# Filler matmuls on the tensor engine through the work-bank ring, with the modulation-row banks re-placed

A Trainium2 kernel in raw Bass, reviewed for correctness before it was run.

## The reference

~~~python
import math
import jax
import jax.numpy as jnp
from jax import lax
import numpy as np
D_MODEL = 1024
BATCH = 1
SEQ = 256
DEPTH = 2
GRID_W = 64
CTX_LEN = 256
N_BRANCH = 4
BR_W = 512
A_HEADS = 4
A_DQK = 64
A_DV = 2 * A_DQK
A_QBLOCK = 128
ROPE_BASE = 10000.0
HY_W = BR_W
HY_ORDER = 2
HY_SHORT = 3
HY_BANDS = 16
HY_EMB = 1 + 2 * HY_BANDS
HY_HID = 64
HY_MIN_DECAY = math.log(1e-2) / 1.5
HY_MAX_DECAY = math.log(1e-2) / 0.3
FN_W = BR_W
FN_GROUPS = 4
DN_HEADS = 4
DN_DK = 128
DN_DV = 128
DN_SHORT = 3
DN_CHUNK = 64
D_FF = 4 * D_MODEL
EPS = 1e-6
OFF_AQ = 0
OFF_AK = OFF_AQ + A_HEADS * 2 * A_DQK
OFF_AV = OFF_AK + A_HEADS * 2 * A_DQK
OFF_HY = OFF_AV + A_HEADS * A_DV
OFF_FN = OFF_HY + (HY_ORDER + 1) * HY_W
OFF_DN = OFF_FN + FN_W
OFF_DZ = OFF_DN + DN_HEADS * (2 * DN_DK + DN_DV)
OFF_DA = OFF_DZ + DN_HEADS * DN_DV
OFF_DB = OFF_DA + 2 * DN_HEADS
N_IN = OFF_DB + 2 * DN_HEADS
kernel_name = 'hybrid_diffattn_hyena_fnet_gdn_dit'
F32 = jnp.float32
def rmsnorm(x, w):
    xf = x.astype(F32)
    y = xf * lax.rsqrt(jnp.mean(xf * xf, axis=-1, keepdims=True) + EPS)
    return (y * w.astype(F32)).astype(x.dtype)
def l2norm(x):
    return x * lax.rsqrt(jnp.sum(x * x, axis=-1, keepdims=True) + EPS)
def centred_conv(u, w):
    k = w.shape[0]
    r = k // 2
    length = u.shape[1]
    up = jnp.pad(u, ((0, 0), (r, r), (0, 0)))
    out = up[:, 0:length] * w[0]
    for i in range(1, k):
        out = out + up[:, i:i + length] * w[i]
    return out
def axial_rope_tables(length):
    rows = length // GRID_W
    row = jnp.repeat(jnp.arange(rows, dtype=F32), GRID_W)
    col = jnp.tile(jnp.arange(GRID_W, dtype=F32), rows)
    n_freq = A_DQK // 4
    inv = ROPE_BASE ** (-jnp.arange(n_freq, dtype=F32) / n_freq)
    ang = jnp.stack([row[:, None] * inv, col[:, None] * inv], axis=1)
    return jnp.cos(ang), jnp.sin(ang)
def apply_axial_rope(x, cos, sin):
    sh = x.shape
    xr = x.astype(F32).reshape(sh[:-1] + (2, 2, A_DQK // 4))
    xa, xb = xr[..., 0, :], xr[..., 1, :]
    cs, sn = cos[:, None, None], sin[:, None, None]
    out = jnp.stack([xa * cs - xb * sn, xb * cs + xa * sn], axis=-2)
    return out.reshape(sh).astype(x.dtype)
def diff_softmax(q, k, v, lam):
    s = jnp.einsum('bhqcd,bhkcd->bhcqk', q.astype(F32), k.astype(F32)) * (A_DQK ** -0.5)
    p = jax.nn.softmax(s, axis=-1)
    a = p[:, :, 0] - lam * p[:, :, 1]
    return jnp.einsum('bhqk,bhkv->bhqv', a, v.astype(F32))
def diff_attention_branch(p, pc, qk_gain, lam_vec, subln_w, lambda_init, need_ctx):
    def split_heads(pp):
        b_, l_, _ = pp.shape
        q = pp[..., OFF_AQ:OFF_AK].reshape(b_, l_, A_HEADS, 2, A_DQK)
        k = pp[..., OFF_AK:OFF_AV].reshape(b_, l_, A_HEADS, 2, A_DQK)
        v = pp[..., OFF_AV:OFF_HY].reshape(b_, l_, A_HEADS, A_DV)
        return rmsnorm(q, qk_gain[0]), rmsnorm(k, qk_gain[1]), v
    b, l = p.shape[:2]
    q, k, v = split_heads(p)
    qc, kc, vc = split_heads(pc)
    cos, sin = axial_rope_tables(l)
    q = apply_axial_rope(q, cos, sin)
    k = apply_axial_rope(k, cos, sin)
    lf = lam_vec.astype(F32)
    lam = jnp.exp(jnp.sum(lf[0] * lf[1])) - jnp.exp(jnp.sum(lf[2] * lf[3])) + lambda_init
    kc_t = kc.transpose(0, 2, 1, 3, 4)
    vc_t = vc.transpose(0, 2, 1, 3)
    k_all = jnp.concatenate([kc_t, k.transpose(0, 2, 1, 3, 4)], axis=2)
    v_all = jnp.concatenate([vc_t, v.transpose(0, 2, 1, 3)], axis=2)
    n_blk = l // A_QBLOCK
    qb = q.reshape(b, n_blk, A_QBLOCK, A_HEADS, 2, A_DQK).transpose(1, 0, 3, 2, 4, 5)
    o = lax.map(lambda blk: diff_softmax(blk, k_all, v_all, lam), qb)
    o = o.transpose(1, 0, 3, 2, 4).reshape(b, l, A_HEADS, A_DV)
    def finish(oo):
        b_, l_ = oo.shape[:2]
        y = rmsnorm(oo, subln_w) * (1.0 - lambda_init)
        return y.reshape(b_, l_, A_HEADS * A_DV).astype(p.dtype)
    y = finish(o)
    yc = None
    if need_ctx:
        oc = diff_softmax(qc.transpose(0, 2, 1, 3, 4), kc_t, vc_t, lam).transpose(0, 2, 1, 3)
        yc = finish(oc)
    return y, yc
def hyena_filter_spectra(length, w1, b1, freq, w2, b2, w3):
    t = jnp.linspace(0.0, 1.0, length, dtype=F32)[:, None]
    w = 2.0 * math.pi * jnp.arange(length, dtype=F32)[:, None] / length
    bands = jnp.linspace(1e-4, HY_BANDS - 1, HY_BANDS, dtype=F32)[None]
    feats = jnp.concatenate([t, jnp.cos(bands * w), -jnp.sin(bands * w)], axis=-1)
    hdn = jnp.sin(freq[0].astype(F32) * (feats @ w1.astype(F32) + b1.astype(F32)))
    hdn = jnp.sin(freq[1].astype(F32) * (hdn @ w2.astype(F32) + b2.astype(F32)))
    h = (hdn @ w3.astype(F32)).reshape(length, HY_ORDER, 2, HY_W)
    deltas = jnp.abs(jnp.linspace(HY_MIN_DECAY, HY_MAX_DECAY, HY_W, dtype=F32))
    h = h * jnp.exp(-t[:, :, None, None] * deltas)
    taps = jnp.concatenate([h[:, :, 0], jnp.zeros((1, HY_ORDER, HY_W), F32), h[:0:-1, :, 1]], axis=0)
    taps = taps / jnp.sum(jnp.abs(taps), axis=0, keepdims=True)
    return jnp.fft.rfft(taps, n=2 * length, axis=0)
def long_conv(z, kf, bias):
    length = z.shape[1]
    zf = jnp.fft.rfft(z, n=2 * length, axis=1)
    return jnp.fft.irfft(zf * kf, n=2 * length, axis=1)[:, :length] + bias * z
def hyena_branch(pp, conv_w, w1, b1, freq, w2, b2, w3, bias):
    length = pp.shape[1]
    u = centred_conv(pp[..., OFF_HY:OFF_FN], conv_w).astype(F32)
    parts = jnp.split(u, HY_ORDER + 1, axis=-1)
    kf = hyena_filter_spectra(length, w1, b1, freq, w2, b2, w3)
    z = parts[-1]
    for n in range(HY_ORDER):
        z = parts[n] * long_conv(z, kf[:, n], bias[n].astype(F32))
    return z.astype(pp.dtype)
def fourier_branch(pp):
    b, l, _ = pp.shape
    u = pp[..., OFF_FN:OFF_DN].astype(F32).reshape(b, l, FN_GROUPS, FN_W // FN_GROUPS)
    y = jnp.fft.fft2(u, axes=(1, 3), norm='ortho').real
    return y.reshape(b, l, FN_W).astype(pp.dtype)
def gated_delta_chunked(q, k, v, g, beta, s0):
    b, h, l, dk = q.shape
    dv = v.shape[-1]
    cs = DN_CHUNK
    n = l // cs
    q = (q * dk ** -0.5).reshape(b, h, n, cs, dk)
    k = k.reshape(b, h, n, cs, dk)
    v = v.reshape(b, h, n, cs, dv)
    beta = beta.reshape(b, h, n, cs)
    gc = jnp.cumsum(g.reshape(b, h, n, cs), axis=-1)
    idx = jnp.arange(cs)
    incl = idx[:, None] >= idx[None, :]
    strict = idx[:, None] > idx[None, :]
    diff = gc[..., :, None] - gc[..., None, :]
    decay = jnp.where(incl, jnp.exp(jnp.where(incl, diff, 0.0)), 0.0)
    kb = k * beta[..., None]
    a_mat = jnp.where(strict, jnp.einsum('bhncd,bhnsd->bhncs', kb, k) * decay, 0.0)
    eye = jnp.eye(cs, dtype=q.dtype)
    t_mat = lax.linalg.triangular_solve(a_mat + eye, jnp.broadcast_to(eye, a_mat.shape),
                                        left_side=True, lower=True, unit_diagonal=True)
    u_c = t_mat @ (v * beta[..., None])
    w_c = t_mat @ (kb * jnp.exp(gc)[..., None])
    intra = jnp.where(incl, jnp.einsum('bhncd,bhnsd->bhncs', q, k) * decay, 0.0)
    q_dec = q * jnp.exp(gc)[..., None]
    k_dec = k * jnp.exp(gc[..., -1:] - gc)[..., None]
    g_last = jnp.exp(gc[..., -1])
    xs = (jnp.moveaxis(u_c, 2, 0), jnp.moveaxis(w_c, 2, 0), jnp.moveaxis(intra, 2, 0),
          jnp.moveaxis(q_dec, 2, 0), jnp.moveaxis(k_dec, 2, 0), jnp.moveaxis(g_last, 2, 0))
    def step(s, inp):
        u_i, w_i, a_i, qd_i, kd_i, gl_i = inp
        v_new = u_i - jnp.einsum('bhck,bhkv->bhcv', w_i, s)
        o_i = jnp.einsum('bhck,bhkv->bhcv', qd_i, s) + jnp.einsum('bhcs,bhsv->bhcv', a_i, v_new)
        s = s * gl_i[..., None, None] + jnp.einsum('bhck,bhcv->bhkv', kd_i, v_new)
        return s, o_i
    s_fin, o = lax.scan(step, s0, xs)
    o = jnp.moveaxis(o, 0, 2).reshape(b, h, l, dv)
    return o, s_fin
def _flip(t, rev):
    return jnp.flip(t, axis=2) if rev else t
def deltanet_branch(p, pc, conv_w, a_log, dt_bias, norm_w, need_ctx):
    def prep(pp):
        b_, l_, _ = pp.shape
        qkv = jax.nn.silu(centred_conv(pp[..., OFF_DN:OFF_DZ], conv_w).astype(F32))
        q, k, v = jnp.split(qkv, [DN_HEADS * DN_DK, 2 * DN_HEADS * DN_DK], axis=-1)
        q = l2norm(q.reshape(b_, l_, DN_HEADS, DN_DK)).transpose(0, 2, 1, 3)
        k = l2norm(k.reshape(b_, l_, DN_HEADS, DN_DK)).transpose(0, 2, 1, 3)
        v = v.reshape(b_, l_, DN_HEADS, DN_DV).transpose(0, 2, 1, 3)
        a = pp[..., OFF_DA:OFF_DB].astype(F32).reshape(b_, l_, 2, DN_HEADS)
        bt = pp[..., OFF_DB:N_IN].astype(F32).reshape(b_, l_, 2, DN_HEADS)
        g = -jnp.exp(a_log.astype(F32)) * jax.nn.softplus(a + dt_bias.astype(F32))
        return q, k, v, g.transpose(2, 0, 3, 1), jax.nn.sigmoid(bt).transpose(2, 0, 3, 1)
    def finish(o, pp):
        b_, l_ = pp.shape[:2]
        z = pp[..., OFF_DZ:OFF_DA].astype(F32).reshape(b_, l_, DN_HEADS, DN_DV)
        y = rmsnorm(o.transpose(0, 2, 1, 3), norm_w) * jax.nn.silu(z)
        return y.reshape(b_, l_, DN_HEADS * DN_DV).astype(pp.dtype)
    qx, kx, vx, gx, bx = prep(p)
    qc, kc, vc, gcc, bcc = prep(pc)
    s0 = jnp.zeros((p.shape[0], DN_HEADS, DN_DK, DN_DV), F32)
    ox = jnp.zeros_like(vx)
    oc = jnp.zeros_like(vc)
    for d in range(2):
        rev = d == 1
        o_c, s_c = gated_delta_chunked(_flip(qc, rev), _flip(kc, rev), _flip(vc, rev),
                                       _flip(gcc[d], rev), _flip(bcc[d], rev), s0)
        o_x, _ = gated_delta_chunked(_flip(qx, rev), _flip(kx, rev), _flip(vx, rev),
                                     _flip(gx[d], rev), _flip(bx[d], rev), s_c)
        ox = ox + _flip(o_x, rev)
        oc = oc + _flip(o_c, rev)
    y = finish(ox, p)
    yc = finish(oc, pc) if need_ctx else None
    return y, yc
def merge_branches(h, ys, w_gate, w_branch, w_o):
    acc = jax.nn.sigmoid(h @ w_gate[0]) * (ys[0] @ w_branch[0])
    for n in range(1, N_BRANCH):
        acc = acc + jax.nn.sigmoid(h @ w_gate[n]) * (ys[n] @ w_branch[n])
    return acc @ w_o
def sq_relu_mlp(h, w1, w2):
    return jnp.square(jax.nn.relu(h @ w1)) @ w2
def setup_inputs(seed: int = 0) -> dict:
    key = jax.random.key(seed)
    ks = jax.random.split(key, 32)
    def nrm(k, shape, scale):
        return jax.random.normal(k, shape, F32) * scale
    L = DEPTH
    dt = jnp.exp(jax.random.uniform(ks[22], (L, 2, DN_HEADS), F32, math.log(1e-3), math.log(1e-1)))
    return {
        'x': nrm(ks[0], (BATCH, SEQ, D_MODEL), 1.0),
        'c': nrm(ks[1], (BATCH, D_MODEL), 1.0),
        'ctx': nrm(ks[2], (BATCH, CTX_LEN, D_MODEL), 1.0),
        'c_ctx': nrm(ks[3], (D_MODEL,), 1.0),
        'w_ada': nrm(ks[4], (L, D_MODEL, 6 * D_MODEL), D_MODEL ** -0.5),
        'b_ada': nrm(ks[5], (L, 6 * D_MODEL), 0.02),
        'norm1': 1.0 + nrm(ks[6], (L, D_MODEL), 0.02),
        'norm2': 1.0 + nrm(ks[7], (L, D_MODEL), 0.02),
        'w_in': nrm(ks[8], (L, D_MODEL, N_IN), D_MODEL ** -0.5),
        'attn_qk_gain': 1.0 + nrm(ks[9], (L, 2, A_DQK), 0.02),
        'attn_lambda': nrm(ks[10], (L, 4, A_DQK), 0.1),
        'attn_subln': 1.0 + nrm(ks[11], (L, A_DV), 0.02),
        'hy_conv': nrm(ks[12], (L, HY_SHORT, (HY_ORDER + 1) * HY_W), HY_SHORT ** -0.5),
        'hy_w1': nrm(ks[13], (L, HY_EMB, HY_HID), HY_EMB ** -0.5),
        'hy_b1': nrm(ks[14], (L, HY_HID), 0.1),
        'hy_freq': 1.0 + nrm(ks[15], (L, 2, HY_HID), 0.05),
        'hy_w2': nrm(ks[16], (L, HY_HID, HY_HID), HY_HID ** -0.5),
        'hy_b2': nrm(ks[17], (L, HY_HID), 0.1),
        'hy_w3': nrm(ks[18], (L, HY_HID, HY_ORDER * 2 * HY_W), HY_HID ** -0.5),
        'hy_bias': nrm(ks[19], (L, HY_ORDER, HY_W), 0.1),
        'dn_conv': nrm(ks[20], (L, DN_SHORT, DN_HEADS * (2 * DN_DK + DN_DV)), DN_SHORT ** -0.5),
        'dn_a_log': jnp.log(jax.random.uniform(ks[21], (L, 2, DN_HEADS), F32, 1.0, 16.0)),
        'dn_dt_bias': dt + jnp.log(-jnp.expm1(-dt)),
        'dn_norm': 1.0 + nrm(ks[23], (L, DN_DV), 0.02),
        'w_gate': nrm(ks[24], (L, N_BRANCH, D_MODEL, D_MODEL), D_MODEL ** -0.5),
        'w_branch': nrm(ks[25], (L, N_BRANCH, BR_W, D_MODEL), BR_W ** -0.5),
        'w_o': nrm(ks[26], (L, D_MODEL, D_MODEL), D_MODEL ** -0.5),
        'w_mlp1': nrm(ks[27], (L, D_MODEL, D_FF), D_MODEL ** -0.5),
        'w_mlp2': nrm(ks[28], (L, D_FF, D_MODEL), D_FF ** -0.5),
    }
def reference(x, c, ctx, c_ctx, w_ada, b_ada, norm1, norm2, w_in, attn_qk_gain, attn_lambda,
              attn_subln, hy_conv, hy_w1, hy_b1, hy_freq, hy_w2, hy_b2, hy_w3, hy_bias,
              dn_conv, dn_a_log, dn_dt_bias, dn_norm, w_gate, w_branch, w_o, w_mlp1, w_mlp2):
    xc = ctx
    for li in range(DEPTH):
        need_ctx = li < DEPTH - 1
        lambda_init = 0.8 - 0.6 * math.exp(-0.3 * li)
        mod = (jax.nn.silu(c) @ w_ada[li] + b_ada[li])[:, None, :]
        mod_c = (jax.nn.silu(c_ctx) @ w_ada[li] + b_ada[li])[None, None, :]
        sh1, sc1, g1, sh2, sc2, g2 = jnp.split(mod, 6, axis=-1)
        sh1c, sc1c, g1c, sh2c, sc2c, g2c = jnp.split(mod_c, 6, axis=-1)
        h = rmsnorm(x, norm1[li]) * (1.0 + sc1) + sh1
        hc = rmsnorm(xc, norm1[li]) * (1.0 + sc1c) + sh1c
        p = h @ w_in[li]
        pc = hc @ w_in[li]
        ya, ya_c = diff_attention_branch(p, pc, attn_qk_gain[li], attn_lambda[li], attn_subln[li],
                                         lambda_init, need_ctx)
        yb = hyena_branch(p, hy_conv[li], hy_w1[li], hy_b1[li], hy_freq[li], hy_w2[li], hy_b2[li],
                          hy_w3[li], hy_bias[li])
        yf = fourier_branch(p)
        yd, yd_c = deltanet_branch(p, pc, dn_conv[li], dn_a_log[li], dn_dt_bias[li], dn_norm[li],
                                   need_ctx)
        x = x + g1 * merge_branches(h, (ya, yb, yf, yd), w_gate[li], w_branch[li], w_o[li])
        h2 = rmsnorm(x, norm2[li]) * (1.0 + sc2) + sh2
        x = x + g2 * sq_relu_mlp(h2, w_mlp1[li], w_mlp2[li])
        if need_ctx:
            yb_c = hyena_branch(pc, hy_conv[li], hy_w1[li], hy_b1[li], hy_freq[li], hy_w2[li],
                                hy_b2[li], hy_w3[li], hy_bias[li])
            yf_c = fourier_branch(pc)
            xc = xc + g1c * merge_branches(hc, (ya_c, yb_c, yf_c, yd_c), w_gate[li], w_branch[li], w_o[li])
            h2c = rmsnorm(xc, norm2[li]) * (1.0 + sc2c) + sh2c
            xc = xc + g2c * sq_relu_mlp(h2c, w_mlp1[li], w_mlp2[li])
    return x
_drawn_inputs = setup_inputs
def setup_inputs(seed=0):
    import zlib
    import numpy as np
    out = dict(_drawn_inputs(seed))
    spreads = {}
    factors = {'norm1': 4.814,
     'norm2': 2.822,
     'attn_qk_gain': 8.0,
     'attn_lambda': 8.0,
     'attn_subln': 60.195,
     'hy_b1': 3.918,
     'hy_freq': 8.0,
     'hy_b2': 3.365,
     'hy_bias': 3.119,
     'dn_norm': 8.0}
    for name, (base, spread) in spreads.items():
        noise = np.random.default_rng([zlib.crc32(name.encode()), seed]).standard_normal(out[name].shape)
        drawn = base * np.exp(spread * noise) if base else spread * noise
        out[name] = jnp.asarray(drawn.astype(out[name].dtype))
    for name, factor in factors.items():
        out[name] = (out[name] * factor).astype(out[name].dtype)
    return out
~~~

## The kernel before

This version passed the check below.

Parts that the change does not touch are left out, as marked.

~~~python
import math
from contextlib import ExitStack
import numpy as np
import concourse.bass as bass
from concourse import mybir
F32 = mybir.dt.float32
F32R = mybir.dt.float32r
ALU = mybir.AluOpType
ACT = mybir.ActivationFunctionType
AX = mybir.AxisListType.X
P = 128
D = 1024
KD = D // P
L = 256
T = 2 * L
NT = T // P
DEPTH = 2
BR_W = 512
HEADS = 4
DFF = 4 * D
N_BRANCH = 4
OFF_AQ, OFF_AK, OFF_AV, OFF_HY, OFF_FN, OFF_DN, OFF_DZ, OFF_DA = 0, 512, 1024, 1536, 3072, 3584, 5120, 5632
EPS = 1e-6
GRID_W = 64
HY_EMB, HY_HID = 33, 64
STRIP = 256
KS = 4
RAW = 4
RING = 2
UNITS = 4
WORK = 4
MODS = 48
ATT, HY, FN, DN = range(N_BRANCH)
TABLE = {}
def constant_table():
# ... lines 36 to 48 left out
    put("ident", i == j)
    put("ones", np.ones((P, P)))
    put("tri0", i <= j)
    put("tri1", i >= j)
# ... lines 53 to 61 left out
    put("eps", np.full((P, 1), EPS))
    put("one", np.ones((P, 1)))
    end_table()
    t, f = np.arange(L)[:, None], np.arange(L)[None, :]
# ... lines 66 to 96 left out
def build(nc, x, c, ctx, c_ctx, w_ada, b_ada, norm1, norm2, w_in, attn_qk_gain, attn_lambda, attn_subln,
# ... lines 98 to 100 left out
    with es:
        def sb(name, shape):
            return es.enter_context(nc.sbuf_tensor(name, shape, F32))
        def sem(name):
            return es.enter_context(nc.semaphore(name))
        tab = sb("tab", [P, table.shape[1]])
        xT = sb("xT", [P, KD, T])
        raw = sb("raw", [P, RAW, KS, STRIP])
        rows = sb("rows", [P, 2, P])
        cols = sb("cols", [P, DEPTH, 2, P])
        mod = sb("mod", [P, DEPTH, MODS, 2])
        modrow = rows[:].rearrange("p a c -> p (a c)")
        rows_of = [rows, None]
        amp = sb("amp", [P, DEPTH, 2, KD, 2])
        rstd = sb("rstd", [P, T])
        rows_of[1] = rstd[:, 0:2 * P].rearrange("p (a c) -> p a c", a=2)
# ... lines 117 to 127 left out
        def sbr(name, shape):
            return es.enter_context(nc.sbuf_tensor(name, shape, F32R))
# ... lines 130 to 134 left out
        BIG = 26624
        with nc.sbuf_tensor("big", [P, BIG], F32) as big:
# ... lines 137 to 140 left out
        ARENA = BIG - ARENA0
# ... lines 142 to 159 left out
        def const(name, rows_=P):
            a, n = TABLE[name]
            return tab[0:rows_, a:a + n]
        ident, ones = const("ident"), const("ones")
        gates_T = rstd[0:16, :]
        eps, one = const("eps"), const("one")
        psum = es.enter_context(nc.psum_tensor("psum", [P, 8, 512], F32))
        unit_bank = [psum[:, b, :] for b in range(UNITS)]
        work_bank = [psum[:, UNITS + b, :] for b in range(WORK)]
        hy_tab = y[:, FN].rearrange("p h t -> p (h t)")
        def hy_matrix(li, i):
# ... lines 171 to 179 left out
        HN = [carve((KD, T), at=8192), y[:, ATT:HY + 1].rearrange("p n h t -> p (n h) t")]
        qkvT = carve((12, T))
        DN_U = 8
# ... lines 183 to 188 left out
        B = 32
# ... lines 190 to 204 left out
        AT = {"qk": a_qk, "v": a_v, "qT": a_qT, "kT": a_kT, "P": [a_P[:, 0], a_P[:, 1]], "aT": a_aT, "o": a_o}
        HYB = dict(zip(("K0", "K1", "z0", "z1", "anti"),
# ... lines 207 to 223 left out
        spectra = nc.dram_tensor("hy_spectra", (DEPTH, P, 2 * 5 * BR_W), F32).ap()
# ... lines 225 to 237 left out
        vm_part, vm_acc, vm_row = carve((BR_W,), (BR_W,), (P,), at=2 * DFF // P // 2 * T)
        vm_banks = []
        gv = small[:, 0:32].rearrange("p (t e) -> p t e", t=NT)
        def sm(a, n=32):
            return small[:, a:a + n]
        G_, BETA, GC, EGC, ETOT, EDL, BEG, SC = 0, 32, 64, 160, 192, 224, 256, 288
        KSS, KR, BR2, BR1 = 512, 528, 288, 320
        O_STAT, QK_STAT, LAM, MAXC, SUMC, HYC = 416, 448, 560, 580, 600, 620
        MT = [[0, 1, 2, 3], [1, 0, 3, 2]]
        BLK = [4, 5, 6, 7, 0, 1, 2, 3, 8, 9, 10, 11]
        DN_STRIPS = [2, 3, 0, 1, 4, 5]
        ROWS_DONE = [7 * 16, 5 * 16]
        HYW = 3 * 16
        HALF = L // 2 + 1
        FILTER_SMALL, FILTER_LARGE = 11 * 16, 3 * 16
        TWO_PI = (6.28125, 0.0019340515136718750, 2 * math.pi - 6.28125 - 0.0019340515136718750)
        ROUND = 12582912.0
        def reads_out(li, m):
            return li < DEPTH - 1 or m >= 2
        def unit_of(e):
            m, d = e // 2, e % 2
            return 4 * d + MT[d][m]
        def its_before(li, e):
            return 8 * li + (e if li < DEPTH - 1 else e - 4)
        UM_AT = [(0, 1, 4, 7, 10, 12, 14), (0, 3, 7, 11, 14, 14, 14)]
        def vm_row_chunk(ph, i):
# ... lines 264 to 303 left out
        consts_loaded = sem("consts_loaded")
        rows_loaded = [sem(f"rows_loaded{i}") for i in range(DEPTH)]
        x_loaded = sem("x_loaded")
        vecs_loaded = sem("vecs_loaded")
# ... lines 308 to 317 left out
        filled = sem("filled")
        work_free = [sem(f"work_free{b}") for b in range(WORK)]
        act_step, dve_step, pool_step = sem("act_step"), sem("dve_step"), sem("pool_step")
        act_left, dve_left, pool_left = sem("act_left"), sem("dve_left"), sem("pool_left")
# ... lines 322 to 330 left out
        S = {n: sem(n) for n in names}
        um_step = [S["vm_step"], S["um_step1"]]
        UM = 2 * (N_BRANCH - 1)
# ... lines 334 to 336 left out
        SD = {n: [sem(f"{n}{d}") for d in range(2)] for n in dnames}
# ... lines 338 to 371 left out
        def toks(li):
            return slice(0, T) if li < DEPTH - 1 else slice(L, T)
        def tiles(li):
            return range(NT) if li < DEPTH - 1 else range(2, NT)
        def streams(li):
            return range(2) if li < DEPTH - 1 else range(1, 2)
        hy_strip, hy_unit, hy_mark = {}, {}, {}
        dn_strip, dn_mark = {}, {}
# ... lines 380 to 435 left out
        FIRST_MODS = 2 * D // STRIP
        ATT_MODS = {3: 8, 7: 9, 11: 10, 15: 11}
        MERGE_CHUNK = 24
# ... lines 439 to 443 left out
        add_mods(0, range(FIRST_MODS))
        for li in range(DEPTH):
            for t in range(12):
                add_dn_strip(li, t)
# ... lines 448 to 463 left out
        load_order = sorted(range(len(strips)), key=wanted)
        slot_no = [0] * len(strips)
        for at, n in enumerate(load_order):
            slot_no[n] = at
        def raw_of(n):
            return raw[:, slot_no[n] % RAW]
        def in_work_bank(li, g):
            return g >= FIRST_MODS
        def turned_in_unit(li, g):
            return FIRST_MODS * li + g + 1
        def turn_bank(li, g):
            return unit_bank[first_unit[("mod", g), li] % UNITS][:, STRIP:2 * STRIP]
        def mod_place(li, g):
            return g
        def strip_loop(key, li):
            s0, u0, m0 = first_strip[key, li], first_unit[key, li], first_mark[key, li]
            assert s0 % RAW == 0 and u0 % UNITS == 0 and split_no[s0] % RING == 0
            assert all(slot_no[n] == n for n in range(s0, s0 + 16))
            return s0, u0, m0
        block = es.enter_context(nc.Block())
        fill_at = {}
        @block.tensor
        def _(pe):
            n_fill = [0]
            n_unit = [0]
            n_strip = [0]
            def fill(key):
                n = n_fill[0]
                n_fill[0] += 1
                fill_at[key] = n
                if n >= WORK:
                    pe.wait_ge(work_free[n % WORK], n // WORK)
                return work_bank[n % WORK]
            def strip():
                n = n_strip[0]
                n_strip[0] += 1
                pe.wait_ge(S["lo_ready"], split_no[n] + 1)
                return whl[:, split_no[n] % RING]
            def plain_strip():
                n = n_strip[0]
                n_strip[0] += 1
                at = slot_no[n]
                pe.wait_ge(strip_loaded[at % RAW], 16 * (at // RAW + 1))
                return raw_of(n)
            def unit():
                n = n_unit[0]
                n_unit[0] += 1
                if n >= UNITS:
                    pe.wait_ge(unit_free[n % UNITS], n // UNITS)
                return unit_bank[n % UNITS]
            def mm(o_, a, b, start=True, stop=True):
                return nc.tensor.matmul(o_, a, b, start=start, stop=stop)
            def mm3(o_, a, b, first, last, shared=False):
                for i, (p_, q_) in enumerate(((0, 0), (1, 0), (0, 1))):
                    m = nc.tensor.matmul(o_, a(p_), b(q_), start=first and i == 0, stop=last and i == 2,
                                         skip_group_check=shared)
                return m
            def block_products(bank, w, cb, act, k0, kh, nk, tk):
                for k in range(KS):
                    m = mm3(bank[:, tk], lambda p_: w[:, p_, k, cb * P:(cb + 1) * P],
                            lambda q_: act(q_, k0 + k), kh + k == 0, kh == nk - 1 and k == KS - 1)
                return m
            def feature_strips(key, li, act, after=None, between=None, part_ready=None):
                assert first_strip[key, li] == n_strip[0] and first_unit[key, li] == n_unit[0]
                n_blocks = {"dn": 12, "wo": 8}[key]
                for s_ in range(n_blocks // 2):
                    banks = [unit(), unit()]
# ... lines 531 to 597 left out
            def mod_turn(li, g):
                pe.wait_ge(S["modrow_ready"], mod_place(li, g) + 1)
                b = fill(("mod", li, g)) if in_work_bank(li, g) else turn_bank(li, g)
                for i in range(2):
                    m = nc.tensor.transpose(b[:, i * P:(i + 1) * P], modrow[:, i * P:(i + 1) * P], ident)
                m.then_inc(filled if in_work_bank(li, g) else S["mod_turned"], 1)
            def turn(bank, src, ids=ident):
                for i, s in enumerate(src):
                    m = nc.tensor.transpose(bank[:, i * P:(i + 1) * P], s, ids)
                return m
            def filter_angles(i):
# ... lines 609 to 621 left out
                for tt in range(2):
                    for dr in range(2):
                        b = fill(("f3", li, n, tt, dr))
                        mm(b, f_s[half, tt * P:(tt + 1) * P], f_w3[half, n, dr * 512:(dr + 1) * 512])\
                            .then_inc(filled, 1)
            def filter_scale(li, n):
                pe.wait_ge(S["hyf_taps"], 2 * li + n + 1)
                b = fill(("fs", li, n))
                for i in range(4):
                    m = mm(b, ones, f_z1[li][n][:, i, :], i == 0, i == 3)
                m.then_inc(filled, 1)
            def filter_spectrum(li, n):
                z = f_z0[li][n]
                for fc in range(4):
                    b = fill(("fk", li, n, fc))
                    for tt in range(2):
                        m = mm(b, f_dft[:, tt, fc * P:(fc + 1) * P], z[:, 2 * tt + fc // 2, :], tt == 0, tt == 1)
                    m.then_inc(filled, 1)
            def filter_nyquist(li, n):
                z = f_z0[li][n]
                b = fill(("fL", li, n))
                for tt in range(2):
                    m = mm(b, f_dft[:, tt, 2 * P:3 * P], z[:, 2 * tt, :], tt == 0, tt == 1)
                m.then_inc(filled, 1)
            def columns(li):
                pe.wait_ge(rows_loaded[li], ROWS_DONE[li])
                b = fill(("cols", li))
                nc.tensor.transpose(b[:, 0:100], rows_of[li][0:100, 0, :], ident[0:100, 0:100])
                n = 52 if li == 0 else 36
                nc.tensor.transpose(b[:, 128:128 + n], rows_of[li][0:n, 1, :], ident[0:n, 0:n]).then_inc(filled, 1)
            def start_():
                pe.wait_ge(consts_loaded, 16)
                columns(0)
                filter_angles(0)
                pe.wait_ge(S["cT_ready"], 2)
                for g in range(FIRST_MODS):
                    mod_group(0, g)
                    if g == 0:
                        filter_angles(1)
                    if g == 1:
                        pe.wait_ge(x_loaded, 32)
                        for k in range(KD):
                            b = fill(("x", k))
                            turn(b, [stage[:, m, k * P:(k + 1) * P] for m in range(NT)]).then_inc(filled, 1)
                        filter_taps(0, 0)
                    if g == 2:
                        filter_taps(0, 1)
                        columns(1)
                    if g == 4:
                        filter_scale(0, 0)
                    if g == 6:
                        filter_spectrum(0, 0)
                        filter_nyquist(0, 0)
                mod_turn(0, FIRST_MODS - 1)
                filter_scale(0, 1)
            def norm(li, which):
                tk = toks(li) if which else slice(0, T)
                n = 2 * li + which
                b = fill(("ms", li, which))
                pe.wait_ge(S["sq_summed"], n + 1)
                mm(b[:, tk], ones, tmp[:, 1, tk], True, False)
                if n:
                    pe.wait_ge(S["last_sq"], 2 * n)
                    mm(b[:, tk], ones, rstd[:, tk], False, False)
                pe.wait_ge(S["last_sq"], 2 * n + 1)
                mm(b[:, tk], ones, tmp[:, 0, tk], False, True).then_inc(filled, 1)
            def dn(li):
                def gates():
                    pe.wait_ge(S["wab_split"], li + 1)
                    b = fill(("gates", li))
                    for k in range(KD):
                        m = mm3(b[0:16, :], lambda p_: wab_hl[:, p_, k, :], lambda q_: hhl[:, q_, k, :],
                                k == 0, k == KD - 1)
                    m.then_inc(filled, 1)
                def gates_by_token():
                    pe.wait_ge(S["gates_turned"], li + 1)
                    b = fill(("dab", li))
                    for m_ in range(NT):
                        m = nc.tensor.transpose(b[:, 16 * m_:16 * m_ + 16], gates_T[:, m_ * P:(m_ + 1) * P],
                                                ident[0:16, 0:16])
                    m.then_inc(filled, 1)
                def sum_of_squares(p_):
                    pe.wait_ge(S["block_sq"], li * 4 + p_ - 3)
                    b = fill(("ss", li, p_))
                    mm(b[:, dn_toks(li, BLK[p_])], ones, sq_slot(li, p_)).then_inc(filled, 1)
                def decay_sums():
                    pe.wait_ge(S["g_ready"], li + 1)
                    b = fill(("gcum", li))
                    bt = b[:, 0:32].rearrange("p (t e) -> p t e", t=NT)
                    for d in range(2):
                        mm(bt[:, :, 4 * d:4 * d + 4], const(f"tri{d}"), gv[:, :, 4 * d:4 * d + 4])
                    m = mm(b[:, 32:64], ones, small[:, 0:32])
                    m.then_inc(filled, 1)
                def by_token(blk):
                    pe.wait_ge(S["block_silu"], li * 12 + BLK.index(blk) + 1)
                    b = fill(("tok", li, blk))
                    turn(b, [qkvT[:, blk, m_ * P:(m_ + 1) * P] for m_ in range(NT)]).then_inc(filled, 1)
                def decay_row(e):
                    pe.wait_ge(S["g_split"], li + 1)
                    b = fill(("gcb", li, e))
                    m_, d = e // 2, e % 2
                    tri = tri_r[:, d, :]
                    for h in range(HEADS):
                        c0 = 8 * m_ + 4 * d + h
                        for p_ in range(2):
                            m = mm(b[:, h * P:(h + 1) * P], g_hl[:, p_, c0:c0 + 1].to_broadcast([P, P]), tri,
                                   p_ == 0, p_ == 1)
                    m.then_inc(filled, 1)
                def heads(b, a, r):
                    for h in range(HEADS):
                        m = mm(b[:, h * P:(h + 1) * P], a(h), r(h))
                    m.then_inc(filled, 1)
                def q_of(m_):
                    return lambda h: qkvT[:, h, m_ * P:(m_ + 1) * P]
                def k_of(m_):
                    return lambda h: qkvT[:, 4 + h, m_ * P:(m_ + 1) * P]
                def head_of(t):
                    return lambda h: t[:, h * P:(h + 1) * P]
                def key_products(m_):
                    pe.wait_ge(S["block_silu"], 12 * li + 4)
# ... lines 742 to 751 left out
                def between(chunk):
                    if li == 0:
                        if chunk == 7:
                            gates()
                        if chunk == 4:
                            filter_nyquist(0, 1)
# ... lines 758 to 773 left out
                    if chunk == 3:
                        gates()
                    if chunk == 5:
                        gates_by_token()
# ... lines 778 to 951 left out
            def att(li):
# ... lines 953 to 962 left out
                A = AT
                slots = hy_slots(li)
                hy_pieces(li, slots[0])
                def head_turned(h):
                    for which in range(2):
# ... lines 968 to 970 left out
                        for m_ in tl:
                            m = nc.tensor.transpose(b[:, m_ * P:(m_ + 1) * P],
                                                    qk_tile(li, which, m_)[:, h * P:(h + 1) * P], ident)
                        m.then_inc(filled, 1)
# ... lines 975 to 1036 left out
            def hy_turned(li, blk):
                pe.wait_ge(S["block_conv"], cv(li, "hy", blk))
                b = fill(("hyu", li, blk))
                for m_ in tiles(li):
                    src = hy_back[:, blk % 2, m_ // 2, :] if m_ % 2 else HYB["cb"][:, blk % 2, m_ * P:(m_ + 1) * P]
                    m = nc.tensor.transpose(b[:, m_ * P:(m_ + 1) * P], src, ident)
                m.then_inc(filled, 1)
            def conv_forward(li, n, s):
# ... lines 1045 to 1055 left out
            def conv_back(li, n, s):
# ... lines 1057 to 1059 left out
                pe.wait_ge(S["zf_ready"], 2 * zz + 1)
                mm(b_o, unwave(li, 2), z[:, 2, :], True, False)
                mm(b_e, unwave(li, 0), z[:, 0, :], True, False)
                pe.wait_ge(S["zf_ready"], 2 * zz + 2)
                mm(b_o, unwave(li, 1), z[:, 1, :], False, True).then_inc(filled, 1)
                mm(b_e, unwave(li, 3), z[:, 3, :], False, True).then_inc(filled, 1)
            def attention_turned(li):
                for i, m_ in enumerate(tiles(li)):
# ... lines 1068 to 1135 left out
            def merge(li):
# ... lines 1137 to 1167 left out
                        um_turn(n, 1)
                if li == 0:
                    um_banks[:] = [work_bank[(n_fill[0] + a) % WORK] for a in (1, 2)]
                    with pe.Fori(0, N_BRANCH - 1) as n:
                        branch(n, mods=True)
                    branch(N_BRANCH - 1)
                else:
                    with pe.Fori(0, N_BRANCH) as n:
                        branch(n)
            def um_sum(n, jj):
                for r in range(2):
                    pe.wait_ge(um_step[r], 8 + 8 * (jj + 1) + n * 16)
                    for q in range(4):
                        m = mm(um_banks[0][32 * q:32 * q + 32, r * P:(r + 1) * P], ones[:, 0:32],
                               um_acc[:, r, q * P:(q + 1) * P])
                m.then_inc(S["vm_summed"], 1)
            def um_turn(n, jj):
                pe.wait_ge(S["vm_copied"], jj + 1 + n * 2)
                pe.wait_ge(S["vm_cols"], jj + 1 + n * 2)
                for r in range(2):
                    m = nc.tensor.transpose(um_banks[1][:, r * P:(r + 1) * P], um_row[:, r * P:(r + 1) * P], ident)
                m.then_inc(S["vm_turned"], 1)
            def tail(li):
                tk = toks(li)
                feature_strips("wo", li, lambda tk: lambda q_, k: acc_hl[:, q_, k, tk],
                               part_ready=lambda k: pe.wait_ge(S["acc_split"], KD * li + k + 1))
                norm(li, 1)
                for hf in range(2):
                    s0, u0, m0 = strip_loop(("mlp1", hf), li)
                    assert s0 == n_strip[0] and u0 == n_unit[0]
                    n_strip[0] += 16
                    n_unit[0] += 16
                    if li == 0 and hf == 0:
                        vm_banks[:] = [work_bank[(n_fill[0] + a) % WORK] for a in (1, 2)]
                    with pe.Fori(0, 4) as i:
                        for e in range(2):
                            for cb in range(2):
                                pe.wait_ge(unit_free[2 * e + cb], u0 // UNITS + i)
                            for kh in range(2):
                                if li == 0 and e and kh:
                                    vm_sum(8 * hf, i)
                                pe.wait_ge(S["lo_ready"], split_no[s0 + 2 * e + kh] + 1 + i * 4)
                                if e == 0 and hf == 0:
                                    both_blocks(unit_bank, whl[:, kh], h_part, kh, tk, h_part_ready(li, 1))
                                    continue
                                for cb in range(2):
                                    m = block_products(unit_bank[2 * e + cb], whl[:, kh], cb, h_part(tk), KS * kh,
                                                       kh, 2, tk)
                                    if kh or cb:
                                        m.then_inc(unit_done, 1)
                        if li == 0:
                            vm_turn(8 * hf, i)
                    s0, u0, m0 = strip_loop(("mlp2", hf), li)
                    assert s0 == n_strip[0] and u0 == n_unit[0]
                    n_strip[0] += 16
                    n_unit[0] += 8
                    with pe.Fori(0, 2) as i:
                        for e in range(2):
                            for cb in range(2):
                                pe.wait_ge(unit_free[2 * e + cb], u0 // UNITS + i)
                            for kc in range(4):
                                if e == 0:
                                    for cb in range(2):
                                        pe.wait_ge(mlp_ready[cb], 1 + 8 * (2 * li + hf) + 2 * (kc + 1))
                                if li == 0 and kc == 3:
                                    vm_sum(8 * hf + 4 + e, i * 2)
                                pe.wait_ge(S["lo_ready"], split_no[s0 + 4 * e + kc] + 1 + i * 8)
# ... lines 1235 to 1240 left out
            def vm_sum(n, i):
                pe.wait_ge(S["vm_step"], 8 + 8 * (UM + n + 1) + i * 8)
                for q in range(4):
                    m = mm(vm_banks[0][32 * q:32 * q + 32, 0:P], ones[:, 0:32], vm_acc[:, q * P:(q + 1) * P])
                m.then_inc(S["vm_summed"], 1)
            def vm_turn(n, i):
                pe.wait_ge(S["vm_copied"], UM + n + 1 + i)
                pe.wait_ge(S["vm_cols"], UM + n + 1 + i)
                nc.tensor.transpose(vm_banks[1][:, 0:P], vm_row, ident).then_inc(S["vm_turned"], 1)
            def leave():
                for i in range(4):
                    b = fill(("out", i))
                    m_, half = 2 + i % 2, i // 2
                    pe.wait_ge(S["x_added"], 24 * DEPTH - 4 + 4 * half)
                    turn(b, [xT[:, 4 * half + k, m_ * P:(m_ + 1) * P] for k in range(4)]).then_inc(filled, 1)
            start_()
            for li in range(DEPTH):
                norm(li, 0)
                if li == 0:
                    filter_spectrum(0, 1)
# ... lines 1261 to 1268 left out
        def filled_bank(eng, key):
            n = fill_at[key]
            eng.wait_ge(filled, n + 1)
            return work_bank[n % WORK]
        def give_fill(eng, key):
            eng.sem_inc(work_free[fill_at[key] % WORK], 1)
        def unit_mark(key, li, i):
            if key == "dn":
# ... lines 1277 to 1308 left out
        def give_unit(eng, key, li, i):
            eng.sem_inc(unit_free[(first_unit[key, li] + i) % UNITS], 1)
        left = {"act": act_left, "dve": dve_left, "pool": pool_left}
        def enter(eng, n):
# ... lines 1313 to 1315 left out
        PHASES = 2
# ... lines 1317 to 1371 left out
        def _(sp):
# ... lines 1373 to 1421 left out
            load_rows(0)
            sp.dma_start(tab[:], table).then_inc(consts_loaded, 16)
            for n in range(first_strip["dn", 0]):
                load_strip(n)
# ... lines 1426 to 1430 left out
                if n == 7:
                    load_vecs(0)
            for li in range(DEPTH):
                for n in range(first_strip["dn", li], first_strip["merge", li]):
                    if li and n == first_strip["dn", li] + RAW:
# ... lines 1436 to 1457 left out
                if li == 0:
                    with sp.Fori(0, N_BRANCH - 1) as n:
                        branch(n, mods=True)
                    branch(N_BRANCH - 1)
                else:
# ... lines 1463 to 1493 left out
        def _(act):
# ... lines 1495 to 1507 left out
            def load_filter():
                for dst, src in [(f_feats[0:HY_EMB, :], feats_table[0:HY_EMB, :])] + \
                        [(small[:, HYC + i:HYC + i + 1], v.rearrange("a b -> (a b)").unsqueeze(1))
                         for i, v in enumerate((hy_b1, hy_b2))] + \
                        [(f_w1[0:HY_EMB, HY_HID * l:HY_HID * (l + 1)], hy_w1[l]) for l in range(DEPTH)] + \
                        [(small[HY_HID * l:HY_HID * (l + 1), HYC + 2 + i:HYC + 3 + i], hy_freq[l, i].unsqueeze(1))
                         for l in range(DEPTH) for i in range(2)]:
                    act.dma_start(dst, src).then_inc(hyf_loaded, 16)
                act.wait_ge(S["hyf_clear"], 1)
                for l in range(DEPTH):
                    half = slice(HY_HID * l, HY_HID * (l + 1))
                    act.dma_start(f_w2[half, half], hy_w2[l]).then_inc(hyf_loaded, 16)
# ... lines 1520 to 1553 left out
            def mod_row(li, g):
# ... lines 1555 to 1563 left out
                if in_work_bank(li, g):
                    step(copy(modrow, work_bank[fill_at["mg", li, g] % WORK][:, 0:STRIP]), S["modrow_ready"])
                    give_fill(act, ("mg", li, g))
                else:
                    u = first_unit[("mod", g), li]
                    step(copy(modrow, unit_bank[u % UNITS][:, 0:STRIP]), S["modrow_ready"])
            def norm(li, which):
                tk = toks(li) if which else slice(0, T)
                n = 2 * li + which
# ... lines 1573 to 1594 left out
                if li and which == 0:
                    act.wait_ge(S["vm_turned"], UM + 16)
                    src = vm_banks[1][:, 0:P].rearrange("p (q m) -> p q m", q=4)[:, :, 0]
                    copy(mod[:, 1, 44:48, 1], src).then_inc(S["vm_cols"], 1)
            def keep_spectra(l):
                act.wait_ge(S["hyf_done"], l + 1)
                act.dma_start(spectra[l], f_K.rearrange("p a b c -> p (a b c)")).then_inc(spectra_kept, 16)
            def dn(li):
# ... lines 1603 to 1616 left out
                def ahead(t):
                    hi_ahead(act, dn_strip[li, t])
                def gates():
                    b = filled_bank(act, ("gates", li))
                    step(copy(gates_T, b[0:16, :]), S["gates_turned"])
                    give_fill(act, ("gates", li))
                def gate_exps():
                    act.wait_ge(S["gate_cols"], 2 * li + 1)
# ... lines 1625 to 1722 left out
                if li == 0:
# ... lines 1724 to 1729 left out
                    ahead(3)
                    gates()
                    filter_taps(1, 0)
                    silu(2)
# ... lines 1734 to 1789 left out
                else:
                    ahead(0)
                    ahead(1)
                    gates()
                    silu(0)
                    silu(1)
# ... lines 1796 to 1912 left out
            def att(li):
# ... lines 1914 to 1944 left out
                def filters_loaded():
                    act.wait_ge(spectra_kept, 16 * DEPTH)
                    act.wait_ge(filled, fill_at["qkT", li, 1, HEADS - 1] + 1)
                    for dst, src in ((HYB["K0"].rearrange("p a b -> p (a b)"), spectra[li, :, 0:4 * BR_W]),
# ... lines 1949 to 2023 left out
            def hyena(li):
# ... lines 2025 to 2053 left out
                for s_ in ss:
                    for g in range(HEADS):
# ... lines 2056 to 2061 left out
                        if li:
                            act.sem_inc(unit_free[(first_unit["fn", li] + HEADS + g) % UNITS], 1)
                        else:
                            give_fill(act, ("fv", li, s_, g))
# ... lines 2066 to 2076 left out
            def merge(li):
# ... lines 2078 to 2099 left out
                def branch(n, last=False):
# ... lines 2101 to 2106 left out
                    for i in range(12):
# ... lines 2108 to 2121 left out
                        if j in (1, 3):
                            for cb in range(2):
# ... lines 2124 to 2127 left out
                                act.wait_ge(S["sg_ready"], 32 * li + n * 8 + 4 * jj + g + 1)
                                act.sem_inc(unit_free[g], 1)
                with act.Fori(0, N_BRANCH - 1) as n:
                    branch(n)
                branch(N_BRANCH - 1, last=True)
                acc_his(range(4, KD))
            def vm_copy(n, i):
                act.wait_ge(S["vm_summed"], UM + n + 2 + i)
                copy(vm_row, vm_banks[0][:, 0:P]).then_inc(S["vm_copied"], 1)
            def vm_columns(ph, i):
                s_, c0 = vm_row_chunk(ph, 0)
                act.wait_ge(S["vm_turned"], UM + 4 * ph + 1 + i)
                src = vm_banks[1][:, 0:P].rearrange("p (q m) -> p q m", q=4)[:, :, 0]
                copy(mod[:, 1, bass.ds(i * 4 + 4 * c0, 4), s_], src).then_inc(S["vm_cols"], 1)
            def mlp(li):
                tk = toks(li)
                for hf in range(2):
                    s0, u0, m0 = strip_loop(("mlp1", hf), li)
                    r0 = 16 * (2 * li + hf)
                    with act.Fori(0, 4) as i:
                        for e in range(2):
# ... lines 2149 to 2152 left out
                            for cb in range(2):
# ... lines 2154 to 2156 left out
                                act.wait_ge(S["relu_ready"], r0 + g + 1 + i * 4)
                                act.sem_inc(unit_free[g], 1)
                        if li == 0:
                            vm_columns(2 * hf, i)
                    s0, u0, m0 = strip_loop(("mlp2", hf), li)
                    last = li == DEPTH - 1 and hf == 1
                    with act.Fori(0, 3 if hf else 4) as i:
                        for kc in range(4):
# ... lines 2165 to 2182 left out
            start_()
            for li in range(DEPTH):
                norm(li, 0)
                dn(li)
                att(li)
# ... lines 2188 to 2195 left out
                wo(li)
                norm(li, 1)
                mlp(li)
            enter(act, ph(DEPTH, 0))
            for i in (0, 2):
                b = filled_bank(act, ("out", i))
                copy(outs[:, 0, i // 2 * 512:(i // 2 + 1) * 512], b).then_inc(S["out_ready"], 1)
        @block.vector
        def _(dve):
            V = nc.vector
# ... lines 2206 to 2218 left out
            ADD, MUL, SUB, MAX = ALU.add, ALU.mult, ALU.subtract, ALU.max
# ... lines 2220 to 2247 left out
            def filter_spectrum(li, n):
                K = f_K[:, n]
# ... lines 2250 to 2253 left out
            def filter_nyquist(li, n):
                K = f_K[:, n]
# ... lines 2256 to 2259 left out
                step(V.memset(K[0:1, 2, :], 0.0), S["hyf_done"] if n else dve_step)
            def columns(li):
                b = filled_bank(dve, ("cols", li))
                n = 52 if li == 0 else 36
# ... lines 2264 to 2266 left out
            def start_():
                step(V.memset(f_w2, 0.0), S["hyf_clear"])
                step(V.memset(csil[:], 0.0))
                columns(0)
                for r in range(2):
                    dve.sem_inc(um_step[r], 8)
# ... lines 2273 to 2331 left out
            def vm_sums(ph, i, step_, j):
                s_, _ = vm_row_chunk(ph, 0)
                dve.wait_ge(vm_loaded[j], 16 * UM + 64 * ph + 16 + i * (16 * step_))
                for k2 in range(2):
# ... lines 2336 to 2344 left out
                    ins.then_inc(S["vm_step"], 1)
            def norm(li, which):
                nn = 2 * li + which
                hn = HN[nn > 0]
# ... lines 2349 to 2419 left out
            def dn(li):
# ... lines 2421 to 2592 left out
                if li == 0:
# ... lines 2594 to 2622 left out
                    read_weights()
                    dve.wait_ge(spectra_kept, 16 * DEPTH)
                    for e in range(4):
                        far(e)
# ... lines 2627 to 2946 left out
        def _(pool):
            G = nc.gpsimd
            def step(ins, s_=pool_step):
                link(pool, ins, s_)
            def norm(li, which):
                n = 2 * li + which
                hn = HN[n > 0]
# ... lines 2954 to 3005 left out
            def dn(li):
# ... lines 3007 to 3026 left out
                if li == 0:
# ... lines 3028 to 3031 left out
                    for t in range(6, 12):
                        low(t)
                    pool.wait_ge(spectra_kept, 16 * DEPTH)
                    clear_u()
                    for j in range(4):
# ... lines 3037 to 3134 left out
_INS = ["x", "c", "ctx", "c_ctx", "w_ada", "b_ada", "norm1", "norm2", "w_in", "attn_qk_gain", "attn_lambda",
        "attn_subln", "hy_conv", "hy_w1", "hy_b1", "hy_freq", "hy_w2", "hy_b2", "hy_w3", "hy_bias", "dn_conv",
        "dn_a_log", "dn_dt_bias", "dn_norm", "w_gate", "w_branch", "w_o", "w_mlp1", "w_mlp2"]
_TABLES = ["table", "hy_table", "fn_table", "feats_table", "decay"]
_OUTS = [((1, L, D), "float32")]
def kernel(**inputs):
# ... lines 3141 to 3147 left out
    for name in _INS + _TABLES:
        a = _np.ascontiguousarray(tables[name] if name in tables else inputs[name])
        arrays[f"in_{name}_dram"] = a
        args.append(nc.dram_tensor(f"in_{name}_dram", a.shape, _mybir.dt.from_np(a.dtype), kind="ExternalInput").ap())
    for i, (shape, dtype) in enumerate(_OUTS):
        dt = _mybir.dt.from_np(_np.dtype(dtype))
        args.append(nc.dram_tensor(f"out_{i}_dram", shape, dt, kind="ExternalOutput").ap())
# ... lines 3155 to 3159 left out
~~~

## The change

The tensor engine idles while it waits for other engines at the start, around each norm and before the second layer's decay sums. The change fills those gaps with throwaway matmuls of `ones` against the constant table, so that the array clock stays up. Each burst takes a regular slot of the four-bank work ring, counts in `filled`, and is handed back by the tensor engine itself because nothing reads the result. The two banks kept for the modulation rows during the first layer's MLP move by one, to account for the extra slot after each norm.

~~~diff
--- before.py
+++ after.py
@@ -493,8 +493,15 @@
                 fill_at[key] = n
                 if n >= WORK:
                     pe.wait_ge(work_free[n % WORK], n // WORK)
                 return work_bank[n % WORK]
+            def cover(key, n, columns=512):
+                at = n_fill[0]
+                b = fill(("cover", key))
+                for _ in range(n):
+                    m = nc.tensor.matmul(b[:, 0:columns], ones, tab[:, 0:columns], start=True, stop=True)
+                m.then_inc(filled, 1)
+                pe.sem_inc(work_free[at % WORK], 1)
             def strip():
                 n = n_strip[0]
                 n_strip[0] += 1
                 pe.wait_ge(S["lo_ready"], split_no[n] + 1)
@@ -651,9 +658,11 @@
                 nc.tensor.transpose(b[:, 128:128 + n], rows_of[li][0:n, 1, :], ident[0:n, 0:n]).then_inc(filled, 1)
             def start_():
                 pe.wait_ge(consts_loaded, 16)
                 columns(0)
+                cover("start", 11)
                 filter_angles(0)
+                cover("angles", 4)
                 pe.wait_ge(S["cT_ready"], 2)
                 for g in range(FIRST_MODS):
                     mod_group(0, g)
                     if g == 0:
@@ -676,16 +685,19 @@
                 filter_scale(0, 1)
             def norm(li, which):
                 tk = toks(li) if which else slice(0, T)
                 n = 2 * li + which
+                if n == 2 * DEPTH - 1:
+                    cover(("sums", n), 4)
                 b = fill(("ms", li, which))
                 pe.wait_ge(S["sq_summed"], n + 1)
                 mm(b[:, tk], ones, tmp[:, 1, tk], True, False)
                 if n:
                     pe.wait_ge(S["last_sq"], 2 * n)
                     mm(b[:, tk], ones, rstd[:, tk], False, False)
                 pe.wait_ge(S["last_sq"], 2 * n + 1)
                 mm(b[:, tk], ones, tmp[:, 0, tk], False, True).then_inc(filled, 1)
+                cover(("norm", n), (1, 8, 8, 4)[n])
             def dn(li):
                 def gates():
                     pe.wait_ge(S["wab_split"], li + 1)
                     b = fill(("gates", li))
@@ -704,8 +716,10 @@
                     pe.wait_ge(S["block_sq"], li * 4 + p_ - 3)
                     b = fill(("ss", li, p_))
                     mm(b[:, dn_toks(li, BLK[p_])], ones, sq_slot(li, p_)).then_inc(filled, 1)
                 def decay_sums():
+                    if li:
+                        cover(("gates", li), 5)
                     pe.wait_ge(S["g_ready"], li + 1)
                     b = fill(("gcum", li))
                     bt = b[:, 0:32].rearrange("p (t e) -> p t e", t=NT)
                     for d in range(2):
@@ -1197,9 +1211,9 @@
                     assert s0 == n_strip[0] and u0 == n_unit[0]
                     n_strip[0] += 16
                     n_unit[0] += 16
                     if li == 0 and hf == 0:
-                        vm_banks[:] = [work_bank[(n_fill[0] + a) % WORK] for a in (1, 2)]
+                        vm_banks[:] = [work_bank[(n_fill[0] + a) % WORK] for a in (2, 3)]
                     with pe.Fori(0, 4) as i:
                         for e in range(2):
                             for cb in range(2):
                                 pe.wait_ge(unit_free[2 * e + cb], u0 // UNITS + i)
~~~

## The check

The check is the build for the chip, then a run in the instruction-level simulator with its race detector on. The run must end, and the outputs must be finite and agree with the reference within bounds. The ways it can end:

A. it passes
B. a data race: two accesses to the same memory (SBUF, PSUM or DRAM) that nothing orders, a PSUM bank conflict among them
C. a semaphore race: a wait that different increments can meet, or an increment or clear that is not ordered with a wait and can change what the wait sees
D. deadlock or hang: instructions wait on each other for ever, whether the build finds the cycle, the simulator stops, or the run times out
E. NaN or inf turns up in an output or on the way
F. wrong values: finite, but they differ from the reference by more than the check allows
G. a read of memory that was never written or still holds another tile's data, or an access out of bounds
H. the build refuses the kernel: no space, an operand or instruction that the hardware rules do not allow, or a check of the builder such as low-precision accumulation
I. the chip stops the program with an error

## The review, before the run

**Ring accounting.** `cover` draws its slot through `fill`, so it waits for `work_free[n % WORK]` to reach `n // WORK` like any other fill. Its last matmul adds one to `filled`, and `pe.sem_inc(work_free[at % WORK], 1)` stands in for the missing reader. Visible consumers use `fill_at[key]`, so their thresholds and banks shift with the ring. No `cover` sits inside a `Fori`, so trace-time counts equal executed counts.

**Early release.** The `sem_inc` can run before the cover's matmuls finish. The only party released is the tensor engine, for fill n+4. The Trainium skill's page on the tensor engine says matmuls start and complete in program order, so the later write lands last. Fill n+4's reader waits on `filled`, which matmul completions raise. Repeated `start=True, stop=True` writes to one bank are same-engine writes in order, and no accumulation group is left open.

**Increments of `work_free`.** The wait for the old release precedes the cover's own increment on the same sequencer. Each value is therefore reached by one ordered increment, and no foreign increment can meet the wait.

**Operands.** `tab[:, 0:512]` appears to be `ident`, `ones`, `tri0` and `tri1`, all finite. It is loaded before `pe.wait_ge(consts_loaded, 16)`, and no visible line writes it later. The output is 512 fp32 columns, exactly one bank.

**Row banks, the riskiest part.** Let K be `n_fill` at `merge(0)`.
- `um_banks` are K+1 and K+2. `ms` of `norm(0,1)` is fill K and its cover is K+1, so the cover overwrites `um_banks[0]`. The last `um_turn` has already waited for `vm_copied` to reach 6, so that bank's last reader is done.
- Then `n_fill` is K+2, and `(2, 3)` gives banks K and K+1 modulo 4.
- `vm_banks[0]` is thus the `ms` bank, and `vm_sum` does not wait on `work_free`. It first runs at e=1, kh=1, after the e=0 products waited on `h_part_ready(li, 1)` for both halves. Those parts need rstd, which is read from `ms`, so the read is ordered before the write.
- `vm_banks[1]` was last written by the cover on the same engine.
- `norm(1,0)` takes K+2 for `ms` and K+3 for its cover. The scalar engine's last read of `vm_banks[1]` (`mod[:, 1, 44:48, 1]`) touches neither.
- The first and second fills of `dn(1)` land on `vm_banks[0]` and `vm_banks[1]`, as they did before. The old ordering still applies.

**Deadlock: less slack in the ring.**
- Start: assuming one fill per `filter_angles`, the covers are fills 1 and 3 and wait on nothing. The `x` fills then wait on `columns(0)` and the angle fills, whose readers are early.
- `norm(0,0)`: the cover and the four `filter_spectrum(0, 1)` fills together wait on the old spectrum's last block, the Nyquist fill, the scale and `ms`. The four spectrum fills waited on that same set before.
- `norm(0,1)`: the cover waits on K-3, a bank that `um_sum` already reused in merge.
- `norm(1,1)`: two covers, `ms` and four output fills still need only the four last fills before them, plus their own.
- `decay_sums` with li=1: the cover waits where `gcum` used to wait. `gcum` now also needs the third-last real fill back. If that fill's reader waited for `gcum`, this would hang. The nearby fills probably include `gates` and `dab`, and `g_ready` itself follows `gates` and `dab`.

**Numerics.** Nothing reads a cover bank before the next real fill, which starts with `start=True` or a transpose.

**Least trust.** The place is the `gcum` slot in the second layer, since its neighbours are not shown. Next come hidden uses of a fixed bank number, and a detector that might object to unsynchronised rewrites of a bank by the tensor engine.

Chances: A 77%, B 8%, C 3%, D 6%, E 1%, F 2%, G 1%, H 2%, I 0%.

Forecast: A.

## The result

The version passed the check.

## An earlier try

An earlier version of this change failed with a data race:

~~~text
PsumBankConflict: PSUM bank conflict (core 0): Activation READ(psum) and the earlier PE WRITE(psum) both use PSUM bank 5, partitions 0-31, and nothing orders them: the earlier instruction is PE instruction #8251 and engine Activation is only synchronized with PE instructions through #8250. Two engines may not access one 2048-byte PSUM bank within the same 32-partition quadrant at the same time, reads included and whether or not their bytes overlap (here partitions 0-127 on PE and 0-127 on Activation): the bank is one single-ported RAM per partition and the hardware does not arbitrate. On trn2 the NEFF runs to completion and NRT reports TRAINIUM_NC_ERROR_TYPE_PSUM_COLLISION (NRT_EXEC_COMPLETED_WITH_ERR, code 1004), a colliding read can return corrupted data and a colliding Activation or DVE write is mostly dropped; measured for every pairing of a PE write, an Activation read or write and a DVE read or write in one block, clean across quadrants and across banks. Order the two with a semaphore wait, or put them on different banks. (neuron-cc's scheduler fences such pairs, in a pass concourse does not run; Tile serializes the accesses to each PSUM bank.)
[cut]
~~~

From that version to this one:

~~~diff
--- before.py
+++ after.py
@@ -680,26 +680,26 @@
                         filter_scale(0, 0)
                     if g == 6:
                         filter_spectrum(0, 0)
                         filter_nyquist(0, 0)
                 mod_turn(0, FIRST_MODS - 1)
                 filter_scale(0, 1)
             def norm(li, which):
                 tk = toks(li) if which else slice(0, T)
                 n = 2 * li + which
+                if n == 2 * DEPTH - 1:
+                    cover(("sums", n), 4)
                 b = fill(("ms", li, which))
                 pe.wait_ge(S["sq_summed"], n + 1)
                 mm(b[:, tk], ones, tmp[:, 1, tk], True, False)
                 if n:
                     pe.wait_ge(S["last_sq"], 2 * n)
                     mm(b[:, tk], ones, rstd[:, tk], False, False)
-                if n == 2 * DEPTH - 1:
-                    cover(("sums", n), 3)
                 pe.wait_ge(S["last_sq"], 2 * n + 1)
                 mm(b[:, tk], ones, tmp[:, 0, tk], False, True).then_inc(filled, 1)
                 cover(("norm", n), (1, 8, 8, 4)[n])
             def dn(li):
                 def gates():
                     pe.wait_ge(S["wab_split"], li + 1)
                     b = fill(("gates", li))
                     for k in range(KD):
                         m = mm3(b[0:16, :], lambda p_: wab_hl[:, p_, k, :], lambda q_: hhl[:, q_, k, :],
~~~

## Which parts matter

Each of these was run through the same check:

- the change without its part at lines 655 to 656 (from `filter_angles(0)`) of the kernel before: passed the check
- the change without its part at lines 680 to 680 (from `b = fill(("ms", li, which))`) of the kernel before: passed the check

## Why

**Order of fills and order of `filled`.** `fill` gives each use of the work ring a number n. Its reader calls `filled_bank`, which does `eng.wait_ge(filled, n + 1)`. All fills share that one counter, so the wait is exact only if the increments come in the order of the numbers. The tensor engine must not start and finish another fill between a `fill(...)` and that fill's last matmul.

The earlier try broke this. It called `cover(("sums", n), 3)` inside `norm` after `b = fill(("ms", li, which))`, with `mm(b[:, tk], ones, tmp[:, 0, tk], False, True).then_inc(filled, 1)` still to come. Let `ms` be number m and the cover m+1. The cover's `m.then_inc(filled, 1)` raised `filled` from m to m+1, which is the value the reader of `ms` waits for. That reader could then read the bank while the last `ms` matmul was not yet ordered before it.

The message fits. Activation read bank 5, which is `work_bank[1]`, and was synchronized with PE only through #8250, while PE #8251 wrote the bank. The scalar engine's read of `ms` is among lines left out, so naming that read is an inference. The diff between the two tries leaves little else to explain it.

In the passing version the cover comes before `b = fill(("ms", li, which))`. The cover is now number m and `ms` is m+1, whose reader waits for m+2. The cover can raise `filled` only to m+1, so the last `ms` matmul alone meets the wait. The `("norm", n)` cover comes after the `ms` increment, and the `decay_sums` cover comes before `b = fill(("gcum", li))`. In the lines shown, neither sits inside an open fill.

**The early hand-back.** `pe.sem_inc(work_free[at % WORK], 1)` may run before the cover's matmuls complete. The only visible waiter on `work_free` is `fill`, on the tensor engine itself. The Trainium skill's page "PSUM — Partial Sum Buffer" says matmuls start and complete in program order. The next fill of that bank therefore writes after the cover, and its reader waits for that next fill's own increment.

**The `um` and `vm` banks.** Let K be the fill count at `merge(0)`. `um_banks` are K+1 and K+2. `norm(0, 1)` takes K for `ms` and K+1 for its cover. The last `um_turn` waits for `vm_copied` at 1+1+2·2 = 6, so `um_banks[0]` has been read before the cover writes it.

With the count at K+2, `for a in (2, 3)` gives banks K and K+1 modulo 4. `norm(1, 0)` then takes K+2 and K+3. The next two fills fall on `vm_banks[0]` and then `vm_banks[1]`, the order that held before the change. With `(1, 2)` kept, the `norm(1, 0)` cover would land on `vm_banks[0]` and the next fill on `vm_banks[1]`, one real fill earlier than before. Whether that would race was not run.

**Keys and operands.** `fill(("cover", key))` wraps the key, so `cover(("gates", li), 5)` does not overwrite `fill_at["gates", li]`. The operands come from `tab`, after `pe.wait_ge(consts_loaded, 16)`.

**Parts left out.** Without the two covers in `start_` the check passed, and without the "sums" cover it also passed. Neither part is needed for correctness, and the later ring stands being shifted by either.

**Not settled.** No run isolates the `vm_banks` shift, the `("norm", n)` covers or the `decay_sums` cover. The reader releases behind the `gcum` slot are among lines left out, and only the passing runs show that they do not deadlock.

## On a chip

A simulator pass does not show whether the covers keep the tensor engine's clock up. The Trainium skill's page "TensorE: Matmul & The Clock Gate" ties that clock to recent activity in free-running windows, and no timing was shown. The early hand-back rests on matmuls completing in program order, which the skill's PSUM page states for the chip.

## The review in hindsight

The forecast was right. Steps that hold up are that "The only party released is the tensor engine, for fill n+4" and the count that puts `vm_banks` on K and K+1, with the next two fills landing "as they did before".

There is one real gap. "Ring accounting" checks that each cover adds one to `filled` and that thresholds shift with `fill_at`. It does not check that increments come in the order of the fill numbers, that is, that no cover lies between a `fill` and its `then_inc(filled, 1)`. That property is the one the earlier try broke, at the "sums" cover in `norm`. The visible lines of `cover`, `filled_bank` and `norm` were enough to state it and to see that it now holds in `norm`.

For `norm(1,1)` the review looked only at deadlock, and it put its least trust in the `gcum` slot.

## What to carry to other kernels

When one counter stands for a sequence of numbered buffers, check that the increments come in the order of the numbers. A producer put inside another's open accumulation can meet the outer buffer's wait too early, as the earlier try did. When filler work takes slots of a ring, recount every bank that was chosen as an offset from the ring's count. A hand-back that does not wait for completion is sound only where the released party is ordered behind the work by other means, here the program order of matmuls on one engine.
